# A change to a kernel

A Trainium2 kernel in Tile for eight cores. Each change is traced through the code before it is run; then its result is given, and at the end why.

## The inputs

From the reference program:

~~~python
D_MODEL = 2048
BATCH = 1
SEQ = 512
DEPTH = 1
HEAD_DIM = 64
A_HEADS = 8
A_WIDTH = A_HEADS * HEAD_DIM
DILATED_PAIRS = ((128, 1), (512, 4), (2048, 16))
B_WIDTH = 512
CONV_WIDTH = 31
C_Q_HEADS = 16
C_KV_HEADS = 2
C_WIDTH = C_Q_HEADS * HEAD_DIM
C_WINDOW = 128
MIX_WIDTH = A_WIDTH + B_WIDTH + C_WIDTH
IN_WIDTHS = (A_WIDTH, A_WIDTH, A_WIDTH,
             B_WIDTH, B_WIDTH,
             C_WIDTH, C_KV_HEADS * HEAD_DIM, C_KV_HEADS * HEAD_DIM)
IN_WIDTH = sum(IN_WIDTHS)
D_FF = -(-(8 * D_MODEL) // (3 * 256)) * 256
BLOCK = 128
EPS = 1e-6
kernel_name = "hybrid_dilated_conformer_swa_sink_block"
_drawn_inputs = setup_float32
def setup_float32(seed: int = 0) -> dict:
    key = jax.random.key(0)
    ks = jax.random.split(key, 17)
    f32 = jnp.float32
    nrm = lambda k, shp: jax.random.normal(k, shp, dtype=f32)
    return {
        "x": nrm(ks[0], (BATCH, SEQ, D_MODEL)),
        "norm1_g": 1.0 + 0.02 * nrm(ks[1], (DEPTH, D_MODEL)),
        "w_in": nrm(ks[2], (DEPTH, D_MODEL, IN_WIDTH)) * D_MODEL ** -0.5,
        "a_q_g": 1.0 + 0.02 * nrm(ks[3], (DEPTH, HEAD_DIM)),
        "a_k_g": 1.0 + 0.02 * nrm(ks[4], (DEPTH, HEAD_DIM)),
        "conv_w": nrm(ks[5], (DEPTH, CONV_WIDTH, B_WIDTH)) * CONV_WIDTH ** -0.5,
        "conv_b": 0.02 * nrm(ks[6], (DEPTH, B_WIDTH)),
        "conv_ln_g": 1.0 + 0.02 * nrm(ks[7], (DEPTH, B_WIDTH)),
        "conv_ln_b": 0.02 * nrm(ks[8], (DEPTH, B_WIDTH)),
        "c_q_g": 1.0 + 0.02 * nrm(ks[9], (DEPTH, HEAD_DIM)),
        "c_k_g": 1.0 + 0.02 * nrm(ks[10], (DEPTH, HEAD_DIM)),
        "c_sinks": 0.5 * nrm(ks[11], (DEPTH, C_Q_HEADS)),
        "w_out": nrm(ks[12], (DEPTH, MIX_WIDTH, D_MODEL)) * MIX_WIDTH ** -0.5,
        "norm2_g": 1.0 + 0.02 * nrm(ks[13], (DEPTH, D_MODEL)),
        "w_gate": nrm(ks[14], (DEPTH, D_MODEL, D_FF)) * D_MODEL ** -0.5,
        "w_up": nrm(ks[15], (DEPTH, D_MODEL, D_FF)) * D_MODEL ** -0.5,
        "w_down": nrm(ks[16], (DEPTH, D_FF, D_MODEL)) * D_FF ** -0.5,
    }
def setup_float32(seed=0):
    import zlib
    import numpy as np
    out = dict(_drawn_inputs(seed))
    spreads = {}
    factors = {'norm1_g': 6.191,
     'a_q_g': 8.0,
     'a_k_g': 8.0,
     'conv_b': 17.287,
     'conv_ln_g': 35.366,
     'conv_ln_b': 36.42,
     'c_q_g': 8.0,
     'c_k_g': 8.0,
     'c_sinks': 200.0,
     'norm2_g': 12.438}
    for name, (base, spread) in spreads.items():
        noise = np.random.default_rng([zlib.crc32(name.encode()), seed]).standard_normal(out[name].shape)
        drawn = base * np.exp(spread * noise) if base else spread * noise
        out[name] = __import__('jax').numpy.asarray(drawn.astype(out[name].dtype))
    for name, factor in factors.items():
        out[name] = (out[name] * factor).astype(out[name].dtype)
    return out
def setup_inputs():
    return {k: jnp.asarray(v).astype(jnp.bfloat16) for k, v in setup_float32(0).items()}
~~~

## The kernel

This version passes the check below. Lines that stand in the diff are not repeated here, as marked.

~~~python
# ... lines 1 to 9 stand in the diff
EPS = 1e-6
NEG = -1e30
GROUP = [list(range(8))]
ALL = ("core_a", "core_b", "hbm")
def input_shard_spec():
    return {
        "conv_w": (None, None, ALL),
        "conv_b": (None, ALL),
        "conv_ln_g": (None, ALL),
        "conv_ln_b": (None, ALL),
        "c_sinks": (None, ALL),
        "w_out": (None, None, ALL),
        "norm2_g": (None, ALL),
        "w_gate": (None, None, ALL),
        "w_up": (None, None, ALL),
        "w_down": (None, None, ALL),
    }
def _tables():
    i = np.arange(128)[:, None]
    j = np.arange(128)[None, :]
    ident = (i == j).astype(np.float32)
    ident2 = (i % 64 == np.arange(64)[None, :]).astype(np.float32)
    blk = (i // 64 == j // 64).astype(np.float32) / 64.0
    def mult(dist):
        m = ((dist >= 0) & (dist <= 128)).astype(np.float32)
        m += ((dist >= 0) & (dist % 4 == 0))
# ... lines 36 to 45 stand in the diff
    V, S, G, T = nc.vector, nc.scalar, nc.gpsimd, nc.tensor
    out = outs[0]
# ... lines 48 to 57 stand in the diff
    with cst as cp, main as mp, wk as wp, psp as pp, pst as pt:
        def bank():
# ... lines 60 to 71 stand in the diff
        xs = mp.tile([128, 4, 256], BF, name="xs")
        mixAB = mp.tile([128, 512], BF, name="mixAB")
        mixC = mp.tile([128, 512], BF, name="mixC")
        gAB = mp.tile([128, 8, 512], BF, name="gAB")
        gC = mp.tile([128, 8, 512], BF, name="gC")
        x1 = mp.tile([128, 2, 512], BF, name="x1")
        x1g = [mp.tile([128, 2, 256], BF, name=f"x1g{h}") for h in range(2)]
        gX = [mp.tile([128, 8, 512], BF, name=f"gX{h}") for h in range(2)]
        st1 = mp.tile([1, 1024], F32, name="st1")
        gst1 = mp.tile([8, 1024], F32, name="gst1")
        st2 = [mp.tile([1, 256], F32, name=f"st2{h}") for h in range(2)]
        gst2 = [mp.tile([8, 256], F32, name=f"gst2{h}") for h in range(2)]
        RB = mp.tile([128, 512], F32, name="RB")
        coll = tc.collective(
            replica_groups=GROUP,
# ... lines 87 to 93 stand in the diff
                sem_i[0] += 1
                inc = cc.remote_dma_broadcast_einops(dst, src, remote_sem=s, repeat=pattern)
                cc.wait_inc(s, inc, acquire=[dst])
# ... lines 97 to 381 stand in the diff
            gL = [lp.tile([128, 4, 256], BF, name=f"gL{h}") for h in range(2)]
            gO = [(gAB, gC)[r // 2][:, :, (r % 2) * 256:(r % 2) * 256 + 256] for r in range(4)]
# ... lines 384 to 393 stand in the diff
                sems=16,
            )
            with coll2 as cc:
                sem_i[0] = 0
                def bcast2(dst, src, pattern="R p f -> S p R f", sizes=None):
                    s = cc.sems[sem_i[0]]
                    sem_i[0] += 1
                    inc = cc.remote_dma_broadcast_einops(dst, src, remote_sem=s, repeat=pattern, sizes=sizes)
                    cc.wait_inc(s, inc, acquire=[dst])
# ... lines 403 to 411 stand in the diff
                    gx = gX[hf][:].rearrange("p r (m c) -> p (r m) c", m=2)
                    for i in range(6):
                        pg = bank()
                        pgv = pg[:].rearrange("p (t c) -> p t c", t=2)
                        at = wp.tile([128, 256], BF, name="at")
                        if i < 5:
                            for t in range(2):
                                for k in range(16):
                                    T.matmul(pgv[:, t, :], wgu[:, k, t * 768 + i * 128:t * 768 + (i + 1) * 128], gx[:, k, :], start=k == 0, stop=k == 15)
                            gu = wp.tile([128, 2, 256], BF, name="gu")
# ... lines 422 to 428 stand in the diff
                                T.matmul(pg[:, 0:256], wgu[:, k, 640:768], gx[:, k, :], start=k == 0, stop=k == 15)
                            gu = wp.tile([64, 2, 256], BF, name="gul")
                            V.tensor_tensor(gu[:, 0, :], pg[0:64, 0:256], Rh[0:64, :], A.mult)
# ... lines 432 to 438 stand in the diff
                    hf, r0 = rb // 2, (rb % 2) * 128
                    pd = bank()
                    n = 0
                    for i in range(5):
                        for r_ in range(8):
                            T.matmul(pd[:, 0:256], gA[hf][i][:, r_, r0:r0 + 128], wd[:, r_, i, :], start=n == 0, stop=False)
                            n += 1
                    for m in range(2):
                        T.matmul(pd[:, m * 128:(m + 1) * 128], x1[:, m, rb * 128:(rb + 1) * 128], ident, start=False, stop=False)
                    for a in range(4):
                        T.matmul(pd[:, 0:256], gL[hf][:, a, r0:r0 + 128], wdl[:, a, :], start=False, stop=a == 3)
                    ob = wp.tile([128, 256], BF, name="ob")
                    V.tensor_copy(ob[:], pd[:, 0:256])
                    bcast2(gO[rb], ob[:])
                    nc.sync.dma_start(out=out[0, rb * 128:(rb + 1) * 128, :].rearrange("p (r c) -> p r c", r=8), in_=gO[rb])
~~~

## The check

Each version is built for the chip and then run in the instruction-level simulator with its race detector on. The run must end, and the outputs must be finite and agree with the reference within bounds. A version can fail by a data race, a semaphore race, a deadlock, NaN or inf, wrong values, a read of memory that it has not written, or a refusal by the build. The simulator fills memory that was never written with NaN and refuses most reads of bytes that still belong to an earlier tile. Tile gives a tile its slot at its first write; tiles of one tag take their slots in the order in which the code first writes them, while other ready work may be reordered; a deadlock over slots is found when the kernel is built. The race detector takes semaphore waits and drains, with what follows from them, as order. Queue order serves between TensorE's matmuls and transposes, except in the row-tile case below; on another engine it does not order a compute instruction's write after an earlier compute instruction's read, whatever the distance. It also counts as data races, when nothing orders them, two engines on one PSUM bank and 32-partition quadrant, reads included; two matmuls from different row tiles of one tiling mode into one bank and quadrant; and two Pool instructions in which different Q7 cores both read or both write the same 16 partitions, the cores being counted from each operand's start partition. A wait on an engine's compute instruction covers its earlier compute instructions. Most reads of SBUF or PSUM bytes last written under another tensor's name are refused, padding included.

## Change 1, to the kernel above

~~~diff
--- before.py
+++ after.py
@@ -1,9 +1,11 @@
+import contextlib
 import numpy as np
 import ml_dtypes
 import concourse.bass as bass
 from concourse import mybir
 BF = mybir.dt.bfloat16
 F32 = mybir.dt.float32
+FR = mybir.dt.float32r
 A = mybir.AluOpType
 AF = mybir.ActivationFunctionType
 AX = mybir.AxisListType
@@ -36,10 +38,12 @@
         m += ((dist >= 0) & (dist % 16 == 0))
         return m
     mC = [np.where((128 * d + i - j >= 0) & (128 * d + i - j <= 127), 0.0, NEG) for d in (1, 0)]
-    mA = [np.where(mult(128 * d + i - j) > 0, 0.0, NEG) for d in (3, 2, 1, 0)]
-    nT = [mult(128 * d + j - i) for d in (0, 1, 2, 3)]
+    ms = [mult(128 * d + i - j) for d in (3, 2, 1, 0)]
+    ln = [np.where(m > 0, np.log(np.maximum(m, 1)), NEG).astype(np.float32) for m in ms]
+    hi = [m.astype(ml_dtypes.bfloat16).astype(np.float32) for m in ln]
+    lo = [np.where(m > 0, a - b, 0.0) for m, a, b in zip(ms, ln, hi)]
     t1 = np.concatenate([ident, ident2, blk], 1)
-    t2 = np.concatenate(mC + mA + nT, 1)
+    t2 = np.concatenate(mC + hi + lo, 1)
     return t1.astype(ml_dtypes.bfloat16), t2.astype(ml_dtypes.bfloat16)
 def kernel(tc, ins, outs):
     nc = tc.nc
@@ -48,10 +52,12 @@
     t1np, t2np = _tables()
     t1d = nc.inline_tensor(t1np, name="tab1")
     t2d = nc.inline_tensor(t2np, name="tab2")
+    dep_info = mybir.DependencyInfo(mybir.DependencyClass.Sync, mybir.DependencyReason.DATA)
+    def after(a, b):
+        tc.add_manual_dep(a.ins, b.ins.name, dep_info)
     cst = tc.sbuf_pool(name="cst", bufs=1)
     main = tc.sbuf_pool(name="main", bufs=1)
     wk = tc.sbuf_pool(name="wk", bufs=3)
-    import contextlib
     stack = contextlib.ExitStack()
     psp = tc.psum_pool(name="psp", bufs=6)
     pst = tc.psum_pool(name="pst", bufs=2)
@@ -60,12 +66,16 @@
             return pp.tile([128, 512], F32, name="bank", tag="bank")
         def bankb():
             return pt.tile([128, 1024], BF, name="bankb", tag="bankb")
+        LNEXP, SILU = "natural_log_exp_and_others", "silu_and_others"
+        act_order = tc.manual_schedule(engines={mybir.EngineType.Activation})
         t1 = cp.tile([128, 320], BF, name="t1")
         ident, ident2, blk = t1[:, 0:128], t1[:, 128:192], t1[:, 192:320]
+        identr = cp.tile([128, 128], FR, name="identr")
         ones = cp.tile([128, 128], BF, name="ones")
-        onesf = cp.tile([8, 128], F32, name="onesf")
-        vec = cp.tile([128, 24], F32, name="vec")
-        ckg = cp.tile([128, 2, 64], BF, name="ckg")
+        onesf = cp.tile([128, 128], F32, name="onesf")
+        g1 = cp.tile([128, 16], F32, name="g1")
+        vec = cp.tile([128, 8], F32, name="vec")
+        ckg = cp.tile([128, 64], BF, name="ckg")
         sink = cp.tile([128, 2], BF, name="sink")
         wo = mp.tile([128, 2, 8, 256], BF, name="wo")
         wgu = mp.tile([128, 16, 1408], BF, name="wgu")
@@ -87,7 +97,7 @@
             shared_outs=[gAB[:], gC[:], gst1[:], gX[0][:], gX[1][:], gst2[0][:], gst2[1][:]],
             sems=10,
         )
-        with tc.sbuf_pool(name="early", bufs=1) as ep, coll as cc:
+        with tc.sbuf_pool(name="early", bufs=1) as ep, coll as cc, act_order:
             sem_i = [0]
             def bcast(dst, src, pattern="R p f -> S p R f"):
                 s = cc.sems[sem_i[0]]
@@ -97,285 +107,320 @@
             hT = ep.tile([128, 16, 512], BF, name="hT")
             w = ep.tile([128, 16, 576], BF, name="w")
             t2 = ep.tile([128, 1280], BF, name="t2")
-            mskC, mskA, nT = t2[:, 0:256], t2[:, 256:768], t2[:, 768:1280]
+            mskC, mskH, mskL = t2[:, 0:256], t2[:, 256:768], t2[:, 768:1280]
+            g1s = ep.tile([16, 128], BF, name="g1s")
             stg = ep.tile([32, 128], BF, name="stg")
             cw = ep.tile([32, 64], BF, name="cw")
             w2 = ep.tile([128, 16], F32, name="w2")
             Wd = ep.tile([128, 16, 64], BF, name="Wd")
             hp = ep.tile([128, 544], BF, name="hp")
             ss = ep.tile([128, 4], F32, name="ss")
-            rstd = ep.tile([128, 4], F32, name="rstd")
-            qA = ep.tile([64, 512], BF, name="qA")
-            kA = ep.tile([64, 512], BF, name="kA")
-            qC = ep.tile([128, 512], BF, name="qC")
-            kC = ep.tile([128, 512], BF, name="kC")
-            vA = ep.tile([128, 4, 128], BF, name="vA")
-            vC = ep.tile([128, 4, 128], BF, name="vC")
-            ckn = ep.tile([128, 4, 2, 64], BF, name="ckn")
+            msx = ep.tile([128, 4], F32, name="msx")
+            e2x = ep.tile([128, 4], F32, name="e2x")
+            rs = ep.tile([128, 4], F32, name="rs")
+            dgR = ep.tile([128, 4, 128], F32, name="dgR")
+            dgE = ep.tile([128, 4, 128], BF, name="dgE")
+            RSB = ep.tile([128, 512], F32, name="RSB")
+            qA = ep.tile([64, 512], FR, name="qA")
+            kA = ep.tile([64, 512], FR, name="kA")
+            qC = ep.tile([64, 2, 512], FR, name="qC")
+            kC = ep.tile([64, 512], FR, name="kC")
+            vA = ep.tile([128, 4, 64], BF, name="vA")
+            vC = ep.tile([128, 4, 64], BF, name="vC")
+            ckn = ep.tile([128, 4, 64], FR, name="ckn")
+            px = stack.enter_context(tc.sbuf_pool(name="px", bufs=1))
+            x = px.tile([128, 4, 2048], BF, name="x")
+            S.dma_start(out=g1s[:], in_=ins["norm1_g"][0].rearrange("(k p) -> k p", p=128))
+            S.dma_start(out=t1[:], in_=t1d[:, :])
             V.memset(stg[:], 0.0)
             V.memset(cw[:], 0.0)
             V.memset(ones[:], 1.0)
             V.memset(onesf[:], 1.0)
             V.memset(hp[:], 0.0)
-            V.memset(vA[:], 1.0)
-            V.memset(vC[:], 1.0)
-            px = stack.enter_context(tc.sbuf_pool(name="px", bufs=1))
-            x = px.tile([128, 4, 2048], BF, name="x")
+            pid = nc.sync.partition_id()
+            kv = nc.sync.snap(pid // 4)
             xv = ins["x"][0]
-            for rb in range(4):
-                nc.sync.dma_start(out=x[:, rb, :], in_=xv[rb * 128:(rb + 1) * 128, :])
-            S.dma_start(out=t1[:], in_=t1d[:, :])
-            S.dma_start(out=stg[0:16, :], in_=ins["norm1_g"][0].rearrange("(k p) -> k p", p=128))
-            S.dma_start(out=cw[0:31, :], in_=ins["conv_w"][0])
-            S.dma_start(out=stg[16:18, :], in_=ins["norm2_g"][0].rearrange("(k p) -> k p", p=128))
-            for row, c0, nm in ((18, 0, "a_q_g"), (18, 64, "a_k_g"), (19, 0, "c_q_g"), (19, 64, "c_q_g"),
-                                (20, 0, "conv_b"), (21, 0, "conv_ln_g"), (22, 0, "conv_ln_b")):
-                S.dma_start(out=stg[row:row + 1, c0:c0 + 64], in_=ins[nm][0:1, :])
-            for d in range(2):
-                S.dma_start(out=ckg[:, d, :], in_=ins["c_k_g"][0:1, :].to_broadcast([128, 64]))
-            S.dma_start(out=sink[:], in_=ins["c_sinks"][0:1, :].to_broadcast([128, 2]))
-            S.dma_start(out=t2[:], in_=t2d[:, :])
-            pid = nc.sync.partition_id()
+            xr = xv.rearrange("(r p) c -> p r c", p=128)
             wi = ins["w_in"][0].rearrange("(k p) c -> p k c", p=128)
-            kv = nc.sync.snap(pid >> 2) if False else nc.sync.snap(pid // 4)
-            segs = [(0, 1536 + pid * 64, 64), (64, 2048 + pid * 64, 64), (128, 2560 + pid * 128, 128),
-                    (384, 3584 + kv * 64, 64), (320, 3712 + kv * 64, 64), (256, 1024 + pid * 64, 64),
-                    (448, pid * 64, 64), (512, 512 + pid * 64, 64)]
-            for c0, off, n in segs:
-                nc.sync.dma_start(out=w[:, :, c0:c0 + n], in_=wi[:, :, bass.ds(off, n)])
-            nc.sync.dma_start(out=xs[:], in_=xv.rearrange("(r p) c -> p r c", p=128)[:, :, bass.ds(pid * 256, 256)])
+            def load_w(c0, off, n, k0=0, k1=16):
+                nc.sync.dma_start(out=w[:, k0:k1, c0:c0 + n], in_=wi[:, k0:k1, bass.ds(off, n)])
+            for c in range(4):
+                nc.sync.dma_start(out=x[:, :, c * 512:c * 512 + 512], in_=xr[:, :, c * 512:c * 512 + 512])
+                if c % 2:
+                    load_w(0, 1536 + pid * 64, 64, c * 4 - 4, c * 4 + 4)
+                    load_w(64, 2048 + pid * 64, 64, c * 4 - 4, c * 4 + 4)
+            G.dma_start(out=cw[0:31, :], in_=ins["conv_w"][0])
+            G.dma_start(out=stg[0:2, :], in_=ins["norm2_g"][0].rearrange("(k p) -> k p", p=128))
+            for row, c0, nm in ((2, 0, "a_q_g"), (2, 64, "a_k_g"), (3, 0, "c_q_g"), (3, 64, "c_q_g"),
+                                (4, 0, "conv_b"), (5, 0, "conv_ln_g"), (6, 0, "conv_ln_b")):
+                G.dma_start(out=stg[row:row + 1, c0:c0 + 64], in_=ins[nm][0:1, :])
+            G.dma_start(out=ckg[:], in_=ins["c_k_g"][0:1, :].to_broadcast([128, 64]))
+            G.dma_start(out=sink[:], in_=ins["c_sinks"][0:1, :].to_broadcast([128, 2]))
+            load_w(128, 2560 + pid * 128, 128)
+            load_w(256, 1024 + pid * 64, 64)
+            load_w(320, 3712 + kv * 64, 64)
+            load_w(384, 3584 + kv * 64, 64)
+            nc.sync.dma_start(out=t2[:], in_=t2d[:, :])
+            load_w(448, pid * 64, 64)
+            load_w(512, 512 + pid * 64, 64)
+            nc.sync.dma_start(out=xs[:], in_=xr[:, :, bass.ds(pid * 256, 256)])
             wov = ins["w_out"][0]
+            nc.sync.dma_start(out=wo[:, 1, :, :], in_=wov[1024:2048, :].rearrange("(r p) c -> p r c", p=128))
             nc.sync.dma_start(out=wo[0:64, 0, :, :], in_=wov[0:512, :].rearrange("(r p) c -> p r c", p=64))
             nc.sync.dma_start(out=wo[64:128, 0, :, :], in_=wov[512:1024, :].rearrange("(r p) c -> p r c", p=64))
-            nc.sync.dma_start(out=wo[:, 1, :, :], in_=wov[1024:2048, :].rearrange("(r p) c -> p r c", p=128))
             wgv = ins["w_gate"][0].rearrange("(k p) c -> p k c", p=128)
             wuv = ins["w_up"][0].rearrange("(k p) c -> p k c", p=128)
+            for kc in range(2):
+                k8 = slice(kc * 8, kc * 8 + 8)
+                nc.sync.dma_start(out=wgu[:, k8, 0:256], in_=wgv[:, k8, 0:256])
+                nc.sync.dma_start(out=wgu[:, k8, 768:1024], in_=wuv[:, k8, 0:256])
+            gu2 = []
             for kc in range(4):
                 k4 = slice(kc * 4, kc * 4 + 4)
-                nc.sync.dma_start(out=wgu[:, k4, 0:704], in_=wgv[:, k4, :])
-                nc.sync.dma_start(out=wgu[:, k4, 768:1408], in_=wuv[:, k4, 0:640])
-            nc.sync.dma_start(out=wgu[:, :, 704:768], in_=wuv[:, :, 640:704])
+                gu2.append(nc.sync.dma_start(out=wgu[:, k4, 256:704], in_=wgv[:, k4, 256:704]))
+                gu2.append(nc.sync.dma_start(out=wgu[:, k4, 1024:1408], in_=wuv[:, k4, 256:640]))
+            gu2.append(nc.sync.dma_start(out=wgu[:, :, 704:768], in_=wuv[:, :, 640:704]))
+            pace = [0]
+            def paced(inst):
+                if pace[0] < len(gu2):
+                    after(gu2[pace[0]], inst)
+                    pace[0] += 1
+            S.preload_act_table_set(LNEXP)
+            pv = bankb()
+            T.transpose(pv[:, 0:16], g1s[:, :], ident[0:16, 0:16])
+            V.tensor_copy(g1[:], pv[:, 0:16])
+            ug = bank()
+            for c in range(4):
+                for j in range(2):
+                    pb = bankb()
+                    for i in range(2):
+                        k = c * 4 + j * 2 + i
+                        for rb in range(4):
+                            T.transpose(pb[:, i * 512 + rb * 128:i * 512 + (rb + 1) * 128], x[:, rb, k * 128:(k + 1) * 128], ident)
+                    for i in range(2):
+                        k = c * 4 + j * 2 + i
+                        if i == 0:
+                            V.tensor_scalar(hT[:, k, :], pb[:, 0:512], g1[:, k:k + 1], None, A.mult)
+                        else:
+                            S.activation(hT[:, k, :], pb[:, 512:1024], AF.Copy, scale=g1[:, k:k + 1])
+                if c % 2:
+                    for k in range(c * 4 - 4, c * 4 + 4):
+                        T.matmul(ug[:], w[:, k, 0:128], hT[:, k, :], start=k == 0, stop=k == 15)
+            junk = px.tile([128, 2048], BF, name="junk")
+            junk2 = px.tile([128, 2048], BF, name="junk2")
+            for rb in range(2):
+                S.activation(junk[:], x[:, rb, :], AF.Square, accum_out=ss[:, rb:rb + 1])
+                V.scalar_tensor_tensor(junk2[:], x[:, rb + 2, :], 1.0, x[:, rb + 2, :], A.mult, A.mult, accum_out=ss[:, rb + 2:rb + 3])
+            V.tensor_scalar(msx[:], ss[:], 1.0 / 2048, EPS, A.mult, A.add)
+            S.activation(rs[:], msx[:], AF.Ln)
+            S.activation(rs[:], rs[:], AF.Exp, scale=-0.5)
+            idb = ident.unsqueeze(1).to_broadcast([128, 4, 128])
+            V.tensor_tensor(dgR[:], idb, rs[:].unsqueeze(2).to_broadcast([128, 4, 128]), A.mult)
+            V.tensor_scalar(e2x[:], msx[:], EPS, None, A.mult)
+            rsb = bank()
+            T.matmul(rsb[:], onesf[:], dgR[:].rearrange("p a b -> p (a b)"), start=True, stop=True)
+            S.copy(RSB[:], rsb[:])
+            stack.close()
+            wa = stack.enter_context(tc.sbuf_pool(name="wa", bufs=2, reuse_waits="tile"))
+            S.preload_act_table_set(SILU)
+            ugs = wa.tile([128, 512], F32, name="ugs", bufs=1)
+            V.tensor_tensor(ugs[:], ug[:], RSB[:], A.mult)
+            th = wa.tile([64, 512], BF, name="th", bufs=1)
+            S.activation(th[:], ugs[64:128, :], AF.Tanh, scale=0.5)
+            V.scalar_tensor_tensor(hp[0:64, 30:542], th[:], 1.0, ugs[0:64, :], A.add, A.mult)
+            V.tensor_copy(hp[64:128, 0:543], hp[0:64, 1:544])
+            V.tensor_tensor(dgE[:], idb, e2x[:].unsqueeze(2).to_broadcast([128, 4, 128]), A.mult)
+            S.preload_act_table_set(LNEXP)
             pv = bankb()
             T.transpose(pv[:, 0:32], stg[:, :], ident[0:32, 0:32])
-            V.tensor_copy(vec[:], pv[:, 0:24])
+            V.tensor_copy(vec[:], pv[:, 0:8])
             T.transpose(pv[0:64, 32:64], cw[:, :], ident[0:32, 0:32])
             V.tensor_scalar(w2[0:64, :], pv[0:64, 32:64:2], 0.5, None, A.mult)
             V.tensor_scalar(w2[64:128, :], pv[0:64, 33:64:2], 0.5, None, A.mult)
             V.tensor_tensor(Wd[:], ident2.unsqueeze(1).to_broadcast([128, 16, 64]),
                             w2[:].unsqueeze(2).to_broadcast([128, 16, 64]), A.mult)
-            qs = cp.tile([128, 1], F32, name="qs")
-            V.tensor_scalar(qs[0:64, :], vec[0:64, 18:19], 0.125, None, A.mult)
-            cqs = cp.tile([128, 1], F32, name="cqs")
-            V.tensor_scalar(cqs[:], vec[:, 19:20], 0.125, None, A.mult)
-            for rb in range(4):
-                junk = px.tile([128, 2048], BF, name="junk")
-                S.activation(junk[:], x[:, rb, :], AF.Square, accum_out=ss[:, rb:rb + 1])
-                lnx = wp.tile([128, 1], F32, name="lnx")
-                V.tensor_scalar(lnx[:], ss[:, rb:rb + 1], 1.0 / 2048, EPS, A.mult, A.add)
-                S.activation(lnx[:], lnx[:], AF.Ln)
-                S.activation(rstd[:, rb:rb + 1], lnx[:], AF.Exp, scale=-0.5)
-                V.tensor_scalar(x[:, rb, :], x[:, rb, :], rstd[:, rb:rb + 1], None, A.mult)
-                for hf in range(2):
-                    pb = bankb()
-                    for k in range(8):
-                        T.transpose(pb[:, k * 128:(k + 1) * 128], x[:, rb, (hf * 8 + k) * 128:(hf * 8 + k + 1) * 128], ident)
-                    dst = hT[:, hf * 8:hf * 8 + 8, rb * 128:(rb + 1) * 128]
-                    srcv = pb[:].rearrange("p (k r) -> p k r", k=8)
-                    if hf == 0:
-                        V.tensor_copy(dst, srcv)
-                    else:
-                        S.copy(dst, srcv)
-            stack.close()
-            wa = stack.enter_context(tc.sbuf_pool(name="wa", bufs=2, reuse_waits="tile"))
-            def scale_w(c0, c1):
-                for k in range(16):
-                    V.tensor_scalar(w[:, k, c0:c1], w[:, k, c0:c1], vec[:, k:k + 1], None, A.mult)
+            qs = cp.tile([128, 2], F32, name="qs")
+            V.tensor_scalar(qs[:], vec[:, 2:4], 0.125, None, A.mult)
+            V.tensor_copy(identr[:], ident)
+            skf = cp.tile([128, 2], F32, name="skf")
+            V.tensor_copy(skf[:], sink[:])
+            nsk = cp.tile([128, 2], F32, name="nsk")
+            V.tensor_scalar(nsk[:], sink[:], -1.0, None, A.mult)
             def proj(c0):
                 ps = bank()
                 for k in range(16):
                     T.matmul(ps[:], w[:, k, c0:c0 + 128], hT[:, k, :], start=k == 0, stop=k == 15)
                 return ps
-            scale_w(0, 128)
-            ps = proj(0)
-            th = wa.tile([64, 512], BF, name="th", bufs=1)
-            S.activation(th[:], ps[64:128, :], AF.Tanh, scale=0.5)
-            V.scalar_tensor_tensor(hp[0:64, 30:542], th[:], 1.0, ps[0:64, :], A.add, A.mult)
-            V.tensor_copy(hp[64:128, 0:543], hp[0:64, 1:544])
+            def norm_stat(ps):
+                sq = wa.tile([128, 512], BF, name="sq")
+                S.activation(sq[:], ps[:], AF.Square)
+                mp_ = bank()
+                T.matmul(mp_[:], ones[:], dgE[:].rearrange("p a b -> p (a b)"), start=True, stop=False)
+                T.matmul(mp_[:], blk, sq[:], start=False, stop=True)
+                r = wa.tile([128, 512], F32, name="qr")
+                S.activation(r[:], mp_[:], AF.Ln)
+                S.activation(r[:], r[:], AF.Exp, scale=-0.5)
+                return r
+            ps = proj(128)
+            r = norm_stat(ps)
+            for h in range(2):
+                hs = slice(h * 64, h * 64 + 64)
+                V.scalar_tensor_tensor(qC[:, h, :], ps[hs, :], qs[hs, 1:2], r[hs, :], A.mult, A.mult)
+            kss = ep.tile([128, 4], F32, name="kss")
+            prs = []
+            for h2 in range(2):
+                pr = bank()
+                prv = pr[:, 0:384].rearrange("p (b c) -> p b c", b=2)
+                prs.append(prv)
+                for b in range(2):
+                    rb = h2 * 2 + b
+                    for k in range(16):
+                        T.matmul(prv[:, b, :], hT[:, k, rb * 128:(rb + 1) * 128], w[:, k, 256:448], start=k == 0, stop=k == 15)
+                for b in range(2):
+                    rb = h2 * 2 + b
+                    ks = wa.tile([128, 64], BF, name="ks")
+                    S.activation(ks[:], prv[:, b, 128:192], AF.Square, accum_out=kss[:, rb:rb + 1])
+                    V.tensor_scalar(vC[:, rb, :], prv[:, b, 64:128], rs[:, rb:rb + 1], None, A.mult)
+                kh = kss[:, h2 * 2:h2 * 2 + 2]
+                V.scalar_tensor_tensor(kh, kh, 1.0 / 64, e2x[:, h2 * 2:h2 * 2 + 2], A.mult, A.add)
+                S.activation(kh, kh, AF.Ln)
+                S.activation(kh, kh, AF.Exp, scale=-0.5)
+                for b in range(2):
+                    rb = h2 * 2 + b
+                    V.scalar_tensor_tensor(ckn[:, rb, :], prv[:, b, 128:192], kss[:, rb:rb + 1], ckg[:], A.mult, A.mult)
+                kp = bank()
+                for b in range(2):
+                    T.matmul(kp[0:64, b * 128:(b + 1) * 128], ckn[:, h2 * 2 + b, :], identr[:], start=True, stop=True)
+                S.copy(kC[:, h2 * 256:h2 * 256 + 256], kp[0:64, 0:256])
+                for b in range(2):
+                    rb = h2 * 2 + b
+                    V.tensor_scalar(vA[:, rb, :], prv[:, b, 0:64], rs[:, rb:rb + 1], None, A.mult)
+            def softmax_T(sp, H, nk, hasmax, tag):
+                nkb = nk // 128
+                spv = sp[:, 0:H * nk].rearrange("p (h c) -> p h c", h=H)
+                negM = wa.tile([128, H], F32, name="negM" + tag)
+                V.tensor_reduce(negM[:], spv, AX.X, A.max, negate=True)
+                if hasmax:
+                    V.tensor_tensor(negM[:], negM[:], nsk[:], A.min)
+                    es = wa.tile([128, H], F32, name="es")
+                    V.tensor_tensor(es[:], negM[:], skf[:], A.add)
+                P = wa.tile([128, H, nk], BF, name="P" + tag, padded_shape=[128, H, 512 // H])
+                den = wa.tile([128, H], F32, name="den" + tag)
+                for h in range(H):
+                    S.activation(P[:, h, :], spv[:, h, :], AF.Exp, bias=negM[:, h:h + 1], accum_out=den[:, h:h + 1])
+                if hasmax:
+                    S.activation(es[:], es[:], AF.Exp)
+                    V.tensor_tensor(den[:], den[:], es[:], A.add)
+                V.reciprocal(den[:], den[:])
+                dg = wa.tile([128, H, 128], BF, name="dg" + tag)
+                V.tensor_tensor(dg[:], ident.unsqueeze(1).to_broadcast([128, H, 128]), den[:].unsqueeze(2).to_broadcast([128, H, 128]), A.mult)
+                tp = bank()
+                for kb in range(nkb):
+                    for h in range(H):
+                        o = (kb * H + h) * 128
+                        T.matmul(tp[:, o:o + 128], P[:, h, kb * 128:(kb + 1) * 128], dg[:, h, :], start=True, stop=True)
+                pT = wa.tile([128, 512], BF, name="pT" + tag)
+                n = nkb * H * 128
+                return pT, tp, n
+            def attC(qb, op):
+                k0 = max(qb - 1, 0)
+                nk = (qb + 1 - k0) * 128
+                sp = bank()
+                for h in range(2):
+                    T.matmul(sp[:, h * nk:(h + 1) * nk], qC[:, h, qb * 128:(qb + 1) * 128], kC[:, k0 * 128:k0 * 128 + nk],
+                             start=h == 0, stop=False, skip_group_check=True)
+                for h in range(2):
+                    T.matmul(sp[:, h * nk:(h + 1) * nk], ident, mskC[:, 256 - nk:256], start=False, stop=h == 1, skip_group_check=True)
+                pT, tp, n = softmax_T(sp, 2, nk, True, "C")
+                paced(V.tensor_copy(pT[:, 0:n], tp[:, 0:n]))
+                c = (qb % 2) * 256
+                for kb in range(nk // 128):
+                    T.matmul(op[0:64, c:c + 256], vC[:, k0 + kb, :], pT[:, kb * 256:kb * 256 + 256], start=kb == 0, stop=kb == nk // 128 - 1)
+            for hf in range(2):
+                op = bank()
+                for u in range(2):
+                    attC(hf * 2 + u, op)
+                opv = op[0:64, :].rearrange("p (b h c) -> p h b c", b=2, h=2)
+                for h in range(2):
+                    V.tensor_copy(mixC[h * 64:h * 64 + 64, hf * 256:hf * 256 + 256].rearrange("p (b c) -> p b c", b=2), opv[:, h])
+                bcast(gC[:, :, hf * 256:hf * 256 + 256], mixC[:, hf * 256:hf * 256 + 256])
             yp = bank()
             for i in range(16):
                 T.matmul(yp[0:64, :], Wd[:, i, :], hp[:, 2 * i:2 * i + 512], start=i == 0, stop=i == 15)
             y = ep.tile([64, 512], BF, name="y")
             ysq = ep.tile([64, 512], BF, name="ysq")
-            V.tensor_scalar(y[:], yp[0:64, :], vec[0:64, 20:21], None, A.add)
+            V.tensor_scalar(y[:], yp[0:64, :], vec[0:64, 4:5], None, A.add)
             V.tensor_tensor(ysq[:], y[:], y[:], A.mult)
             for j, t in enumerate((y, ysq)):
                 sp = bank()
                 T.matmul(sp[0:1, :], ones[0:64, 0:1], t[:], start=True, stop=True)
-                S.copy(st1[:, j * 512:(j + 1) * 512], sp[0:1, :])
+                V.tensor_copy(st1[:, j * 512:(j + 1) * 512], sp[0:1, :])
             bcast(gst1[:], st1[:], "R p f -> S (R p) f")
-            def norm_stat(ps):
-                sq = wa.tile([128, 512], BF, name="sq")
-                S.activation(sq[:], ps[:], AF.Square)
-                mp_ = bank()
-                T.matmul(mp_[:], blk, sq[:], start=True, stop=True)
-                r = wa.tile([128, 512], F32, name="qr")
-                V.tensor_scalar(r[:], mp_[:], EPS, None, A.add)
-                S.activation(r[:], r[:], AF.Ln)
-                S.activation(r[:], r[:], AF.Exp, scale=-0.5)
-                return r
-            scale_w(128, 448)
-            ps = proj(128)
-            r = norm_stat(ps)
-            V.scalar_tensor_tensor(qC[:], ps[:], cqs[:], r[:], A.mult, A.mult)
-            for h2 in range(2):
-                pr = bank()
-                prv = pr[:, 0:384].rearrange("p (b c) -> p b c", b=2)
-                for b in range(2):
-                    rb = h2 * 2 + b
-                    for k in range(16):
-                        T.matmul(prv[:, b, :], hT[:, k, rb * 128:(rb + 1) * 128], w[:, k, 256:448], start=k == 0, stop=k == 15)
-                V.tensor_copy(vA[:, h2 * 2:h2 * 2 + 2, 0:64], prv[:, :, 0:64])
-                V.tensor_copy(vC[:, h2 * 2:h2 * 2 + 2, 0:64], prv[:, :, 64:128])
-                ks = wa.tile([128, 2, 64], F32, name="ks")
-                S.activation(ks[:], prv[:, :, 128:192], AF.Square)
-                kss = wa.tile([128, 2], F32, name="kss")
-                V.tensor_reduce(kss[:], ks[:], AX.X, A.add)
-                V.tensor_scalar(kss[:], kss[:], 1.0 / 64, EPS, A.mult, A.add)
-                S.activation(kss[:], kss[:], AF.Ln)
-                S.activation(kss[:], kss[:], AF.Exp, scale=-0.5)
-                for b in range(2):
-                    rb = h2 * 2 + b
-                    for d in range(2):
-                        V.scalar_tensor_tensor(ckn[:, rb, d, :], prv[:, b, 128:192], kss[:, b:b + 1], ckg[:, d, :], A.mult, A.mult)
-            pb = bankb()
-            for rb in range(4):
-                T.transpose(pb[:, rb * 128:(rb + 1) * 128], ckn[:, rb, :, :].rearrange("p a b -> p (a b)"), ident)
-            S.copy(kC[:], pb[:, 0:512])
-            def attend(q, k, vv, po, hf, dil, dst, head):
-                negM = wa.tile([128, 2], F32, name="negM")
-                mm = wa.tile([128, 2, 512], BF, name="mm")
-                nb = []
-                for u in range(2):
-                    qb = hf * 2 + u
-                    k0 = 0 if dil else max(qb - 1, 0)
-                    nk = (qb + 1 - k0) * 128
-                    msk = mskA[:, (3 - qb) * 128:512] if dil else mskC[:, 256 - nk:256]
-                    sp = bank()
-                    T.matmul(sp[:, 0:nk], q[po:po + 64, qb * 128:(qb + 1) * 128], k[po:po + 64, k0 * 128:k0 * 128 + nk], start=True, stop=False)
-                    T.matmul(sp[:, 0:nk], ident, msk, start=False, stop=True)
-                    V.tensor_reduce(negM[:, u:u + 1], sp[:, 0:nk], AX.X, A.max, negate=True)
-                    nb.append((qb, k0, nk, msk))
-                if not dil:
-                    nsk = wa.tile([128, 1], F32, name="nsk")
-                    V.tensor_scalar(nsk[:], sink[:, head:head + 1], -1.0, None, A.mult)
-                    V.tensor_scalar(negM[:], negM[:], nsk[:], None, A.min)
-                nmb = wa.tile([128, 2], BF, name="nmb")
-                V.tensor_copy(nmb[:], negM[:])
-                nmf = wa.tile([128, 2], F32, name="nmf")
-                V.tensor_copy(nmf[:], nmb[:])
-                for u, (qb, k0, nk, msk) in enumerate(nb):
-                    V.tensor_scalar(mm[:, u, 0:nk], msk, nmf[:, u:u + 1], None, A.add)
-                op = bank()
-                if not dil:
-                    es = wa.tile([128, 2], F32, name="es")
-                    V.tensor_scalar(es[:], nmf[:], sink[:, head:head + 1], None, A.add)
-                    zt = wa.tile([128, 2, 128], BF, name="zt")
-                    V.memset(zt[:, :, 0:64], 0.0)
-                    S.activation(zt[:, :, 64:128], es[:].unsqueeze(2).to_broadcast([128, 2, 64]), AF.Exp)
-                kbs = sorted({kb for (_, k0, nk, _) in nb for kb in range(k0, k0 + nk // 128)})
-                first = True
-                groups, cur, w_ = [], [], 0
-                for kb in kbs:
-                    qbs = [u for u, (qb, k0, nk, _) in enumerate(nb) if k0 <= kb <= qb]
-                    wd_ = 128 * len(qbs)
-                    if w_ + wd_ > 512:
-                        groups.append(cur)
-                        cur, w_ = [], 0
-                    cur.append((kb, qbs, w_, wd_))
-                    w_ += wd_
-                groups.append(cur)
-                for grp in groups:
-                    sp = bank()
-                    tot = grp[-1][2] + grp[-1][3]
-                    st = True
-                    for kb, qbs, off, wd_ in grp:
-                        q0 = nb[qbs[0]][0] * 128
-                        T.matmul(sp[:, off:off + wd_], k[po:po + 64, kb * 128:(kb + 1) * 128], q[po:po + 64, q0:q0 + wd_],
-                                 start=st, stop=False, skip_group_check=True)
-                        st = False
-                    for kb, qbs, off, wd_ in grp:
-                        for jn, u in enumerate(qbs):
-                            k0 = nb[u][1]
-                            T.matmul(sp[:, off + jn * 128:off + jn * 128 + 128], mm[:, u, (kb - k0) * 128:(kb - k0 + 1) * 128], ident,
-                                     start=False, stop=True, skip_group_check=True)
-                    pT = wa.tile([128, 512], BF, name="pT")
-                    S.activation(pT[:, 0:tot], sp[:, 0:tot], AF.Exp)
-                    if dil:
-                        for kb, qbs, off, wd_ in grp:
-                            d0 = nb[qbs[0]][0] - kb
-                            V.tensor_tensor(pT[:, off:off + wd_], pT[:, off:off + wd_], nT[:, d0 * 128:d0 * 128 + wd_], A.mult)
-                    for kb, qbs, off, wd_ in grp:
-                        T.matmul(op[:, qbs[0] * 128:qbs[0] * 128 + wd_], vv[:, kb, :], pT[:, off:off + wd_],
-                                 start=first, stop=False, skip_group_check=True)
-                        first = False
-                if not dil:
-                    for u in range(2):
-                        T.matmul(op[:, u * 128:(u + 1) * 128], zt[:, u, :], ident, start=False, stop=True, skip_group_check=True)
-                rc = wa.tile([64, 256], F32, name="rc")
-                S.activation(rc[:], op[64:128, 0:256], AF.Ln)
-                S.activation(rc[:], rc[:], AF.Exp, scale=-1.0)
-                V.tensor_tensor(dst, op[0:64, 0:256], rc[:], A.mult)
-            for hf in range(2):
-                for h in range(2):
-                    attend(qC, kC, vC, h * 64, hf, False, mixC[h * 64:h * 64 + 64, hf * 256:hf * 256 + 256], h)
-                bcast(gC[:, :, hf * 256:hf * 256 + 256], mixC[:, hf * 256:hf * 256 + 256])
+            psA = proj(448)
+            r = norm_stat(psA)
+            V.scalar_tensor_tensor(qA[:], psA[0:64, :], qs[0:64, 0:1], r[0:64, :], A.mult, A.mult)
+            V.scalar_tensor_tensor(kA[:], psA[64:128, :], vec[64:128, 2:3], r[64:128, :], A.mult, A.mult)
             mu = bank()
-            T.matmul(mu[0:64, :], onesf[:, 0:64], gst1[:, 0:512], start=True, stop=True)
+            T.matmul(mu[0:64, :], onesf[0:8, 0:64], gst1[:, 0:512], start=True, stop=True)
             e2 = bank()
-            T.matmul(e2[0:64, :], onesf[:, 0:64], gst1[:, 512:1024], start=True, stop=True)
-            mus = wa.tile([64, 512], F32, name="mus")
+            T.matmul(e2[0:64, :], onesf[0:8, 0:64], gst1[:, 512:1024], start=True, stop=True)
+            mus = wa.tile([64, 512], F32, name="mus", bufs=1)
             V.tensor_scalar(mus[:], mu[0:64, :], 1.0 / 512, None, A.mult)
-            mu2 = wa.tile([64, 512], F32, name="mu2")
-            V.tensor_tensor(mu2[:], mus[:], mus[:], A.mult)
-            var = wa.tile([64, 512], F32, name="var")
-            V.scalar_tensor_tensor(var[:], e2[0:64, :], 1.0 / 512, mu2[:], A.mult, A.subtract)
+            var = wa.tile([64, 512], F32, name="var", bufs=1)
+            V.tensor_tensor(var[:], mus[:], mus[:], A.mult)
+            V.scalar_tensor_tensor(var[:], e2[0:64, :], 1.0 / 512, var[:], A.mult, A.subtract)
             V.tensor_scalar(var[:], var[:], 0.0, EPS, A.max, A.add)
             S.activation(var[:], var[:], AF.Ln)
             S.activation(var[:], var[:], AF.Exp, scale=-0.5)
-            yc = wa.tile([64, 512], F32, name="yc")
-            V.tensor_tensor(yc[:], y[:], mus[:], A.subtract)
-            V.tensor_tensor(yc[:], yc[:], var[:], A.mult)
-            scale_w(448, 576)
-            ps = proj(448)
-            r = norm_stat(ps)
-            V.scalar_tensor_tensor(qA[:], ps[0:64, :], qs[0:64, :], r[0:64, :], A.mult, A.mult)
-            V.scalar_tensor_tensor(kA[:], ps[64:128, :], vec[64:128, 18:19], r[64:128, :], A.mult, A.mult)
+            V.tensor_tensor(mus[:], y[:], mus[:], A.subtract)
+            V.tensor_tensor(mus[:], mus[:], var[:], A.mult)
+            S.preload_act_table_set(SILU)
+            S.activation(mixAB[64:128, :], mus[:], AF.Silu, scale=vec[0:64, 5:6], bias=vec[0:64, 6:7])
+            S.preload_act_table_set(LNEXP)
+            bcast(gAB[64:128, :, :], mixAB[64:128, :])
+            def attA(qb, op):
+                nk = (qb + 1) * 128
+                sp = bank()
+                T.matmul(sp[:, 0:nk], qA[:, qb * 128:(qb + 1) * 128], kA[:, 0:nk], start=True, stop=False)
+                T.matmul(sp[:, 0:nk], ident, mskH[:, 512 - nk:512], start=False, stop=False)
+                T.matmul(sp[:, 0:nk], ident, mskL[:, 512 - nk:512], start=False, stop=True)
+                pT, tp, n = softmax_T(sp, 1, nk, False, "A")
+                paced(V.tensor_copy(pT[:, 0:n], tp[:, 0:n]))
+                c = (qb % 2) * 128
+                for kb in range(qb + 1):
+                    T.matmul(op[0:64, c:c + 128], vA[:, kb, :], pT[:, kb * 128:kb * 128 + 128], start=kb == 0, stop=kb == qb)
             for hf in range(2):
-                attend(qA, kA, vA, 0, hf, True, mixAB[0:64, hf * 256:hf * 256 + 256], 0)
-                if hf == 0:
-                    S.activation(mixAB[64:128, :], yc[:], AF.Silu, scale=vec[0:64, 21:22], bias=vec[0:64, 22:23])
-                    bcast(gAB[64:128, :, :], mixAB[64:128, :])
+                op = bank()
+                for u in range(2):
+                    attA(hf * 2 + u, op)
+                paced(V.tensor_copy(mixAB[0:64, hf * 256:hf * 256 + 256], op[0:64, 0:256]))
                 bcast(gAB[0:64, :, hf * 256:hf * 256 + 256], mixAB[0:64, hf * 256:hf * 256 + 256])
             stack.close()
             for hf in range(2):
                 c0 = hf * 256
+                po = bank()
+                n = 0
+                for t, src in ((1, gC), (0, gAB)):
+                    for m in range(2):
+                        pm = po[:, m * 256:(m + 1) * 256]
+                        for k in range(8):
+                            T.matmul(pm, wo[:, t, k, m * 128:(m + 1) * 128], src[:, k, c0:c0 + 256], start=n == 0, stop=False, skip_group_check=True)
+                            n += 1
+                        if t == 1:
+                            for b in range(2):
+                                T.matmul(pm[:, b * 128:(b + 1) * 128], xs[:, hf * 2 + b, m * 128:(m + 1) * 128], ident, start=False, stop=False, skip_group_check=True)
                 sps = bank()
                 for m in range(2):
-                    po_ = bank()
-                    n = 0
-                    for t, src in ((1, gC), (0, gAB)):
-                        for k in range(8):
-                            T.matmul(po_[:, 0:256], wo[:, t, k, m * 128:(m + 1) * 128], src[:, k, c0:c0 + 256], start=n == 0, stop=False)
-                            n += 1
-                    for b in range(2):
-                        T.matmul(po_[:, b * 128:(b + 1) * 128], xs[:, hf * 2 + b, m * 128:(m + 1) * 128], ident, start=False, stop=b == 1)
-                    S.activation(x1g[hf][:, m, :], po_[:, 0:256], AF.Copy, scale=vec[:, 16 + m:17 + m])
-                    V.tensor_copy(x1[:, m, c0:c0 + 256], po_[:, 0:256])
+                    pm = po[:, m * 256:(m + 1) * 256]
+                    S.activation(x1g[hf][:, m, :], pm, AF.Copy, scale=vec[:, m:m + 1])
+                    V.tensor_copy(x1[:, m, c0:c0 + 256], pm)
+                bcast(gX[hf][:], x1g[hf][:].rearrange("p m r -> p (m r)"))
+                for m in range(2):
+                    pm = po[:, m * 256:(m + 1) * 256]
                     sq1 = wp.tile([128, 256], BF, name="sq1")
-                    S.activation(sq1[:], po_[:, 0:256], AF.Square)
+                    S.activation(sq1[:], pm, AF.Square)
                     T.matmul(sps[0:1, 0:256], ones[:, 0:1], sq1[:], start=m == 0, stop=m == 1)
                 V.tensor_copy(st2[hf][:], sps[0:1, 0:256])
-                bcast(gX[hf][:], x1g[hf][:].rearrange("p m r -> p (m r)"))
                 bcast(gst2[hf][:], st2[hf][:], "R p f -> S (R p) f")
         with tc.sbuf_pool(name="late", bufs=1, reuse_waits="tile") as lp:
             gA = [[lp.tile([128, 8, 256], BF, name=f"gA{h}{i}") for i in range(5)] for h in range(2)]
@@ -384,10 +429,12 @@
             wd = lp.tile([128, 8, 5, 256], BF, name="wd")
             wdl = lp.tile([128, 4, 256], BF, name="wdl")
             wdv = ins["w_down"][0].rearrange("(r f) c -> r f c", r=8)
+            wds = []
             for r in range(8):
-                nc.sync.dma_start(out=wd[:, r, :, :], in_=wdv[r, 0:640, :].rearrange("(i p) c -> p i c", p=128))
+                wds.append(nc.sync.dma_start(out=wd[:, r, :, :], in_=wdv[r, 0:640, :].rearrange("(i p) c -> p i c", p=128)))
+            wdls = []
             for r in range(8):
-                nc.sync.dma_start(out=wdl[r * 16:r * 16 + 16, :, :], in_=wdv[r, 640:704, :].rearrange("(p a) c -> p a c", a=4))
+                wdls.append(nc.sync.dma_start(out=wdl[r * 16:r * 16 + 16, :, :], in_=wdv[r, 640:704, :].rearrange("(p a) c -> p a c", a=4)))
             coll2 = tc.collective(
                 replica_groups=GROUP,
                 shared_outs=[t[:] for g in gA for t in g] + [t[:] for t in gL] + [gAB[:], gC[:]],
@@ -403,9 +450,10 @@
                 for hf in range(2):
                     c0 = hf * 256
                     rs = bank()
-                    T.matmul(rs[:, 0:256], onesf[:], gst2[hf][:], start=True, stop=True)
+                    T.matmul(rs[:, 0:256], onesf[0:8, :], gst2[hf][:], start=True, stop=True)
                     rt = wp.tile([128, 256], F32, name="rt")
                     V.tensor_scalar(rt[:], rs[:, 0:256], 1.0 / 2048, EPS, A.mult, A.add)
+                    S.preload_act_table_set(LNEXP)
                     S.activation(rt[:], rt[:], AF.Ln)
                     S.activation(RB[:, c0:c0 + 256], rt[:], AF.Exp, scale=-0.5)
                     Rh = RB[:, c0:c0 + 256]
@@ -422,7 +470,11 @@
                             V.tensor_tensor(gu[:], pgv, Rh.unsqueeze(1).to_broadcast([128, 2, 256]), A.mult)
                             sg = wp.tile([128, 256], BF, name="sg")
                             S.activation(sg[:], gu[:, 0, :], AF.Silu)
-                            V.tensor_tensor(at[:], sg[:], gu[:, 1, :], A.mult)
+                            done = V.tensor_tensor(at[:], sg[:], gu[:, 1, :], A.mult)
+                            t_ = hf * 6 + i
+                            if t_ < 8:
+                                after(wds[t_], done)
+                                after(wdls[t_], done)
                             bcast2(gA[hf][i][:], at[:])
                         else:
                             for k in range(16):
@@ -432,7 +484,10 @@
                             V.tensor_tensor(gu[:, 1, :], pg[64:128, 0:256], Rh[64:128, :], A.mult)
                             sg = wp.tile([64, 256], BF, name="sgl")
                             S.activation(sg[:], gu[:, 0, :], AF.Silu)
-                            V.tensor_tensor(at[0:64, :], sg[:], gu[:, 1, :], A.mult)
+                            done = V.tensor_tensor(at[0:64, :], sg[:], gu[:, 1, :], A.mult)
+                            if hf == 0:
+                                after(wds[5], done)
+                                after(wdls[5], done)
                             bcast2(gL[hf][:], at[0:64, :],
                                    "R (q a) f -> S (R q) a f", {"a": 4})
                 for rb in range(4):
~~~

### Trace

1. The diff, hunk by hunk.
 - Imports: `contextlib` moves up, `FR` (float32r) is added.
 - Tables: `t2` becomes mC (2 blocks), `hi` (4), `lo` (4).
 - `after` adds a Sync edge; Activation gets a manual schedule.
 - `cp`: `identr`, a 128-row `onesf`, `g1`, an 8-column `vec`, a smaller `ckg`.
 - `ep`: `g1s`, `msx`, `e2x`, `rs`, `dgR`, `dgE`, `RSB`; float32r q/k; 64-wide v.
 - Loads: x in column chunks, `w` in pieces, small vectors on Pool, `wgu` split with nine DMAs paced.
 - Norm 1: raw x is transposed and scaled by `g1`; the row rstd is applied after projection.
 - Attention: row softmax, then transpose and normalisation by one matmul with diag(1/den).
 - Output projection: both m halves share one bank. Late phase: `wd`/`wdl` loads are paced.

2. Tables. Width is (2+4+4)·128 = 1280, the tile's width. `zip(ms, ln, hi)` gives m, a, b, so `lo` = ln − hi where m > 0, else 0. For qb=3, `mskH[:, 0:512]` is d=3..0 against keys 0..511; for qb=0, `mskH[:, 384:512]` is d=0. The count becomes a log bias, the same weighting as the removed `nT`. Masked entries are −1e30, and each causal row keeps its diagonal, so den cannot be zero.

3. Vector indices. `stg` rows 0-1 are norm2, 2 is a_q|a_k, 3 is c_q twice, 4 conv_b, 5 ln_g, 6 ln_b. Reads: `vec[:, m]` norm2; `qs = vec[:, 2:4]`·0.125, column 1 for C, column 0 for A; `vec[64:128, 2:3]` a_k; 4, 5, 6 for the conv. All agree. The memset of `stg` precedes the Pool DMAs, and Tile tracks that overlap.

4. Is every byte of `w` and `wgu` written? At c=1, `load_w(0,…,0,8)` and at c=3 `(8,16)` fill columns 0:128 for all 16 k. Columns 128, 256, 320, 384, 448, 512 follow with 128 or 64 each, up to 576. In `wgu`: 0:256, 256:704, 704:768, 768:1024, 1024:1408. No gap.

5. Norm 1 algebra. `dgR[p,rb,j]` is ident·rs, so ones^T·dgR places rs of token rb·128+j in every partition. `ugs = ug*RSB` applies it. q and k use raw projections: mean(raw²)+EPS·msx under the root equals the original norm after cancelling rs. `dgE` supplies EPS·msx through the first matmul of `mp_`, with `start=True`, then `blk` adds. `vA` and `vC` multiply by `rs[:, rb]`. `ss` columns 0,1 come from ScalarE and 2,3 from VectorE before `msx` reads all four.

6. Operand legality. `qC[:, 1, :]` reads ps, qs and r all at partition 64 and writes partition 0; the two SBUF inputs share a quadrant. `hp` reads `th` and `ugs` at 0. `kp` takes `ckn` [128,64] and `identr`, both float32r, giving 64×128 outputs. `onesf`/`dgR` are both F32. No Pool instruction touches PSUM; Pool only issues DMAs.

7. PSUM bits. `sp` in attC: h=0 has start, h=1 does not. The Trainium skill's PSUM page says `first_mm` clears bits over the whole bank and a flagless matmul overwrites where the bit is clear, so h=1 overwrites its own columns and the masks then add. `op` with u=1 starts afresh: it clears bits, not data, and u=0 is already finished. `po`: only n=0 starts; m=1's first matmul finds clear bits. After t=1, `xs` adds once per m, then t=0 adds. No matmul there sets stop; the same page says the last flag has no effect, and `skip_group_check` is set.

8. Slots. Tag `bank` has six: `ug` is held over the transposes, which use `bankb`. In attention the order is sp, tp, op, sp, tp, so at most five are needed together, within the six slots. `bankb` has two, with readers directly after the writes. ScalarE in program order waits on nothing traced later.

9. Could pacing close a cycle? Calls to `paced`: four in attC, four in attA, two more for `mixAB`, so ten for nine DMAs (8+1). Each such DMA fills `wgu` columns first used in the late phase, which none of the awaited copies needs. In the late phase `t_` covers 0..4, the hf=0 tail 5, then 6 and 7; `wd` is read only by the down projection, after all of them. No cycle in either edge direction.

10. Semaphores. Broadcasts: gC 2, gst1 1, gAB conv 1, gAB heads 2, gX 2, gst2 2 = 10, equal to `sems=10`. Each takes its own index in code order.

11. Space, in bytes with 32-byte rounding. `cst` 2272. `main` 108544. `wk` 5632·3 = 16896. `early` 60832. `px` 16384+4096+4096 = 24576. Total 213120. With 224 KiB less 16 KiB the figure is 212992, so this is 128 over if every pool is fully reserved at once. Without rounding (180 bytes less) it is 212940, inside.

12. That total includes `kss`, `y` and `ysq` (2080 bytes), first written after `stack.close()` ends `px`; without them it is 211040. The Trainium skill gives the usable size only as about 208 KiB. The `wa` phase: tags sum to 23616, below `px`. The late phase has 67584 in place of early plus wa. The space question stays open by a hair rather than proven.

13. Race check of shared banks: `pb` is read by VectorE and ScalarE in halves, `po` by both. These are tracked tiles, so waits order the same-bank pairs. `mixC` halves are written before their broadcast.

14. Weighing. The arithmetic, indices, semaphore count and pacing close. The riskiest new access is the second half of the shared `po` bank without a start, closed by the single `start=n == 0` clearing the whole bank. The remaining threat is a build refusal for space, over by 128 bytes only under the strictest count. The forecast is a pass, with that refusal as the main alternative.

Verdict before the run: it passes the check (chance of passing: 62 in 100).

### Result

The version was refused by the build.

~~~text
ValueError: Not enough space for pool "px" with 24 kb per partition, max_allocated=0 in MemoryType.SB. There was 23.71875 kb per partition left
Pool allocated at kernel.py:151
~~~

## Trying a fix

Step 11 found this: `px` with `x`, `junk` and `junk2` is 24576 bytes, the message's 24 kb. The 23.71875 kb left is 24288 bytes, so it lacks 288, not step 11's 128. A repair must free 288; `junk2`, never read, can yield 4096.

~~~diff
--- before.py
+++ after.py
@@ -208,8 +208,7 @@
                         T.matmul(ug[:], w[:, k, 0:128], hT[:, k, :], start=k == 0, stop=k == 15)
             junk = px.tile([128, 2048], BF, name="junk")
-            junk2 = px.tile([128, 2048], BF, name="junk2")
             for rb in range(2):
                 S.activation(junk[:], x[:, rb, :], AF.Square, accum_out=ss[:, rb:rb + 1])
-                V.scalar_tensor_tensor(junk2[:], x[:, rb + 2, :], 1.0, x[:, rb + 2, :], A.mult, A.mult, accum_out=ss[:, rb + 2:rb + 3])
+                V.scalar_tensor_tensor(x[:, rb + 2, :], x[:, rb + 2, :], 1.0, x[:, rb + 2, :], A.mult, A.mult, accum_out=ss[:, rb + 2:rb + 3])
             V.tensor_scalar(msx[:], ss[:], 1.0 / 2048, EPS, A.mult, A.add)
             S.activation(rs[:], msx[:], AF.Ln)
~~~

`px` falls to 20480 bytes against 24288 left, and `wa` at 23616 also fits. The squares overwrite rows 2 and 3 of `x` after every transpose, whose reads Tile orders before the write; nothing reads those rows later, and ScalarE reads rows 0 and 1. The in-place operands match exactly. The main risk is a fault in the large rewrite that the refusal hid, such as a race or a slot deadlock. Chance of passing: 68 in 100.

The patched version passed the check.

The run confirms that the version builds and passes with `px` at 20480 bytes; it was not run on a chip. The patch cures the shortage and keeps the rest of the change. It gives up a possible overlap: VectorE's squares, which only read `x` before, must now wait for the transposes of rows 2 and 3. Giving both engines `junk` would free the same 4096 bytes but order their writes; no run tested that.

## Why change 1 failed

The deciding rule fits the message: an SBUF pool needs room for the `bufs` slots of every tag, each as large as the tag's largest tile, when it is placed, beside every SBUF pool still open. Before the change, room protected these lines: `early` was 50240 bytes and `px` 20480, and with `cst` 1856, `main` 108544 and `wk` 16992 (it still held `lnx`, 32 bytes in each of three buffers) they came to 198112, well below the Trainium skill's SBUF figure of about 208 KiB.

On a chip. The build refuses this version, so no program exists and nothing reaches a chip.

The trace in hindsight. Step 11 added up the right pools, and its sums recount correctly. Step 12 then went wrong: it took out `kss`, `y` and `ysq` (2080 bytes) because they are "first written after `stack.close()`". That assumed a pool occupies only what has been written so far. The message contradicts it: the room it leaves fits `early` counted whole to within 160 bytes, which no printed line accounts for, whereas leaving out 2080 would miss by 2240.

The code pointed the same way: `early` stays open around `px`, so the two must fit together, and `kss`, `y` and `ysq` are `ep` tiles with `bufs=1`. Step 11 also offered the unrounded total, 212940, as an escape, although its own 32-byte rounding was the count to keep.

Step 14 called this the "strictest count" and forecast a pass against it. The exact shortage could not be had from the print, but an excess could.

To carry over. When a change adds tiles to nested SBUF pools near the limit, add each open pool at its full rounded size, with tiles written only later included, and treat any excess as a build refusal.
